# A change to a kernel

A Trainium2 kernel in raw Bass. Each change is traced through the code before it is run; then its result is given, and at the end why.

## The inputs

From the reference program:

~~~python
D_MODEL = 1024
BATCH = 1
SEQ = 512
DEPTH = 1
HG_HEADS = 4
HG_KDIM = 128
HG_VDIM = 128
HG_WIDTH = HG_HEADS * HG_KDIM
HG_CHUNK = 64
ATT_GROUPS = ((128, 1), (512, 4), (2048, 16))
ATT_HEADS_PER_GROUP = 4
ATT_HEAD_DIM = 128
N_ATT_HEADS = ATT_HEADS_PER_GROUP * len(ATT_GROUPS)
ATT_QKV_WIDTH = N_ATT_HEADS * ATT_HEAD_DIM
ATT_WIDTH = ATT_HEADS_PER_GROUP * ATT_HEAD_DIM
ATT_BLOCK = 128
ALIBI_MAX = 8.0
COL_WIDTHS = (HG_WIDTH, HG_WIDTH, HG_HEADS * HG_VDIM, HG_HEADS * HG_VDIM,
              ATT_QKV_WIDTH, ATT_QKV_WIDTH, ATT_QKV_WIDTH, D_MODEL, D_MODEL)
IN_COLS = sum(COL_WIDTHS)
D_FF = 2816
CONV_W = 3
N_MOD = 6
EPS = 1e-6
kernel_name = "hybrid_hgrn2_dilated_attn_convffn_adaln"
_drawn_inputs = setup_inputs
def setup_inputs(seed: int = 0) -> dict:
    key = jax.random.key(seed)
    ks = jax.random.split(key, 18)
    nrm = jax.random.normal
    f32 = jnp.float32
    D = D_MODEL
    return {
        "x": nrm(ks[0], (BATCH, SEQ, D), f32),
        "c": nrm(ks[1], (BATCH, D), f32),
        "w_ada": nrm(ks[2], (DEPTH, D, N_MOD * D), f32) * (0.5 * D ** -0.5),
        "b_ada": nrm(ks[3], (DEPTH, N_MOD * D), f32) * 0.01,
        "g_norm_mix": 1.0 + 0.02 * nrm(ks[4], (DEPTH, D), f32),
        "w_in": nrm(ks[5], (DEPTH, D, IN_COLS), f32) * D ** -0.5,
        "lb_logits": 0.1 * nrm(ks[6], (DEPTH + 1, HG_WIDTH), f32),
        "g_hg_norm": 1.0 + 0.02 * nrm(ks[7], (DEPTH, HG_HEADS, HG_VDIM), f32),
        "w_branch_a": nrm(ks[8], (DEPTH, HG_HEADS * HG_VDIM, D), f32) * (HG_HEADS * HG_VDIM) ** -0.5,
        "w_branch_b": nrm(ks[9], (DEPTH, ATT_WIDTH, D), f32) * ATT_WIDTH ** -0.5,
        "w_out": nrm(ks[10], (DEPTH, D, D), f32) * D ** -0.5,
        "g_norm_ffn": 1.0 + 0.02 * nrm(ks[11], (DEPTH, D), f32),
        "w_up": nrm(ks[12], (DEPTH, D, 2 * D_FF), f32) * D ** -0.5,
        "conv_w": nrm(ks[13], (DEPTH, CONV_W, D_FF), f32) * CONV_W ** -0.5,
        "conv_b": 0.01 * nrm(ks[14], (DEPTH, D_FF), f32),
        "w_down": nrm(ks[15], (DEPTH, D_FF, D), f32) * D_FF ** -0.5,
        "g_final": 1.0 + 0.02 * nrm(ks[16], (D,), f32),
    }
def setup_inputs(seed=0):
    import zlib
    import numpy as np
    out = dict(_drawn_inputs(seed))
    spreads = {}
    factors = {'b_ada': 3.143,
     'g_norm_mix': 4.412,
     'lb_logits': 8.0,
     'g_hg_norm': 7.074,
     'g_norm_ffn': 13.767,
     'conv_b': 39.059,
     'g_final': 8.287}
    for name, (base, spread) in spreads.items():
        noise = np.random.default_rng([zlib.crc32(name.encode()), seed]).standard_normal(out[name].shape)
        drawn = base * np.exp(spread * noise) if base else spread * noise
        out[name] = __import__('jax').numpy.asarray(drawn.astype(out[name].dtype))
    for name, factor in factors.items():
        out[name] = (out[name] * factor).astype(out[name].dtype)
    return out
~~~

## The kernel

This version passes the check below. Parts that the changes do not touch are left out, as marked.

~~~python
from contextlib import ExitStack
import numpy as np
import concourse.bass as bass
from concourse import mybir
F32 = mybir.dt.float32
F32R = mybir.dt.float32r
I8 = mybir.dt.int8
ALU = mybir.AluOpType
ACT = mybir.ActivationFunctionType
AX_X = mybir.AxisListType.X
P = 128
D = 1024
S = 512
KT = D // P
# ... lines 15 to 38 left out
U_UP = U_OUT + 4
# ... lines 40 to 45 left out
SLOT_DIAG = 4
SLOT_LEVEL = 6
SLOT_KDT, SLOT_UPD, SLOT_O, SLOT_SS = 12, 13, 15, 16
SLOT_STAT = U_PAIR + 3 * PAIRS + 2
# ... lines 50 to 56 stand in the diff
    _n = MOD_FIRST + sum(len(v) for v in MOD_UNITS.values())
    MOD_UNITS[_u] = tuple(range(_n, _n + (2 if _u in MOD_TWICE else 1)))
def pair(p):
    g = p // 2
# ... lines 61 to 63 left out
def plan_banks():
    uses, table, turn = [0] * 8, {}, {"gemm": 0, "small": 0, "rows": 0, "start": 0, "mod1": 0, "fourth": 0, "turn": 0}
    def use(name, pool):
        banks = {"gemm": (0, 1, 2), "small": (3, 4, 5, 6, 7), "rows": (2,), "start": (3, 4),
                 "mod1": (5,), "fourth": (7,),
# ... lines 69 to 73 left out
    use("cT", "mod1")
    use("vec", "rows")
    for k in range(KT):
        use(("xT", 0, k), "start")
    for j in range(KT // 2):
        use(("mod1", j), "mod1")
# ... lines 80 to 87 left out
    for half in range(2):
# ... lines 89 to 142 left out
BANKS = plan_banks()
# ... lines 144 to 151 left out
def layer_kernel(nc, x, c, w_ada, b_ada, g_norm_mix, w_in, lb_logits, g_hg_norm, w_branch_a, w_branch_b, w_out,
                 g_norm_ffn, w_up, conv_w, conv_b, w_down, g_final, out):
    with ExitStack() as ctx:
# ... lines 155 to 157 left out
        raw = [at(f"w_raw{i}", 120 + 8 * i, [P, 2048]) for i in range(2)]
        whi = [at(f"w_hi{i}", 136 + 8 * i, [P, 2048], F32R) for i in range(2)]
# ... lines 160 to 163 left out
        h_hi = at("h_hi", 168, [P, KT, S], F32R)
        h_lo = at("h_lo", 184, [P, KT, S], F32R)
        x_in = at("x_in", 0, [P, TT, D])
        xn_in = at("xn_in", 16, [P, TT, D])
        ada = [at(f"ada{j}", 32 + 16 * j, [P, KT, 512]) for j in range(KT // 2)]
        part = at("part", 96, [P, 2, 512])
# ... lines 170 to 221 left out
        B_ADA, G_MIX, G_FFN, G_HG, LB, N_VEC = 0, 48, 56, 64, 68, 76
        off = 200.0
        def small(name, cols, rows=P, dt=F32):
# ... lines 225 to 229 left out
        ones = small("ones", P)
# ... lines 231 to 235 left out
        vec_rows = small("vec_rows", P, N_VEC)
        conv_rows = small("conv_rows", P, 88)
# ... lines 238 to 241 left out
        csilu = small("csilu", 8)
# ... lines 243 to 261 left out
        bank = [ctx.enter_context(nc.psum_tensor(f"bank{i}", [P, 512], F32)) for i in range(8)]
        def sem(name):
            return ctx.enter_context(nc.semaphore(name))
        full = [sem(f"bank_full{b}") for b in range(8)]
        free = [sem(f"bank_free{b}") for b in range(8)]
        raw_in = [sem(f"raw_in{i}") for i in range(2)]
        hi_done = sem("hi_done")
# ... lines 269 to 275 left out
        ada_in = [[sem(f"ada_in{j}_{half}") for half in range(2)] for j in range(KT // 2)]
# ... lines 277 to 291 left out
        xn_done = [sem("xn_act"), sem("xn_dve")]
        xn2_done = [sem(f"xn_ffn_tile{t}") for t in range(TT)]
        h2_tmp_done, h2_hi_done = sem("h2_tmp_done"), sem("h2_hi_done")
# ... lines 295 to 302 stand in the diff
        f_done, logf_done = sem("f_done"), sem("logf_done")
        d1_done, e_done, z_done, p_done = sem("d1_done"), sem("e_done"), sem("z_done"), sem("p_done")
        eg_done, kdif_done, ke_done, kdec_done = sem("eg_done"), sem("kdif_done"), sem("ke_done"), sem("kdec_done")
# ... lines 306 to 320 left out
        def claim(eng, name):
            b, n = BANKS[name]
            if n:
                eng.wait_ge(free[b], n)
            return bank[b]
        def filled(ins, name):
            ins.then_inc(full[BANKS[name][0]], 1)
        def ready(eng, name):
            b, n = BANKS[name]
            eng.wait_ge(full[b], n + 1)
            return bank[b]
        def release(ins, name):
            ins.then_inc(free[BANKS[name][0]], 1)
        def evacuated(eng, name):
            b, n = BANKS[name]
            eng.wait_ge(free[b], n + 1)
        def h_part(k):
            return h_tmp[:, k % 4, :]
        HALF = [slice(0, S // 2), slice(S // 2, S)]
# ... lines 340 to 347 left out
        def cols_of(w, c0):
            return w[0][:, bass.ds(c0, 256)].rearrange("(k p) c -> p k c", p=P)
        def unit_source(u):
            if u < U_PAIR:
                return cols_of(w_in, 256 * u)
            if u < U_HG:
                p, what = divmod(u - U_PAIR, 3)
                return cols_of(w_in, (C_AQ, C_AK, C_AV)[what] + 256 * p)
            if u < U_GA:
                return cols_of(w_in, C_HG + 256 * (u - U_HG))
            if u < U_A:
                return cols_of(w_in, C_GATES + 256 * (u - U_GA))
# ... lines 360 to 362 left out
            return cols_of(w_out, 256 * (u - U_OUT))
# ... lines 364 to 367 left out
        def _(sp):
            def rows(dst, r0, src, n):
                sp.dma_start(dst[r0:r0 + n, :], src).then_inc(vec_in, 16)
            def load_unit(u, src, slot):
                sp.wait_ge(hi_done, u - 1)
                sp.wait_ge(lo_done, u - 1)
                width = src.shape[2]
                sp.dma_start(raw[slot][:, :].rearrange("p (k c) -> p k c", c=width), src).then_inc(raw_in[slot], 16)
# ... lines 376 to 398 stand in the diff
                if u == U_B + 2:
                    ready(sp, ("g", U_B - 1, 3))
                    sp.wait_ge(yblo_done, HEADS)
                    sp.dma_start(x1[:, :, :], x_tok).then_inc(x_again, 16)
                    sp.dma_start(gf_row[:, :], g_final.rearrange("(a d) -> a d", a=1).broadcast_to([P, D])).then_inc(gf_in, 16)
                if u >= 3:
                    load_unit(u, unit_source(u), u % 2)
                if u - 1 == MOD_SLOT:
                    ready(sp, ("o", HEADS - 1))
                for n in MOD_UNITS.get(u - 1, ()):
                    if n >= MOD_FIRST + 2:
                        sp.wait_ge(part_done, n - MOD_FIRST - 1)
                    sp.dma_start(ada2[n % 2][:, :, :], cols_of(w_ada, 256 * n)).then_inc(ada2_in[n % 2], 16)
            with sp.Fori(0, FT // 2) as i:
                load_unit(2 * i + U_UP, cols_of(w_up, i * 256), 0)
                load_unit(2 * i + U_UP + 1, cols_of(w_up, i * 256 + D_FF), 1)
            def down_rows(i):
                return w_down[0][bass.ds(i * 256, 256), :].rearrange("(k p) c -> p k c", p=P)
            with sp.Fori(0, FT // 4) as i:
# ... lines 418 to 420 left out
            for t in range(TT - 2):
                sp.wait_ge(y_done, t + 1)
                sp.dma_start(out_tok[:, t, :], x1[:, t, :]).then_inc(out_done, 16)
            for t, half in ((TT - 2, 1), (TT - 1, 0), (TT - 1, 1), (TT - 2, 0)):
                cols = slice(512 * half, 512 * half + 512)
                sp.wait_ge(y_last[2 * (t - TT + 2) + half], 1)
                sp.dma_start(out_tok[:, t, cols], x1[:, t, cols]).then_inc(out_done, 16)
            sp.wait_ge(out_done, 16 * (TT + 2))
        @block.gpsimd
        def _(pool):
# ... lines 431 to 440 left out
            link(pool.memset(ones[:, :], 1.0))
            link(pool.memset(mhalf[:, :], -0.5))
            pool.memset(epsc[:, :], EPS).then_inc(consts, 1)
            def inverse_root(first, n):
                cols = slice(first, first + n)
                link(pool.tensor_scalar(rstd[:, cols], ssq[:, cols], 1.0 / D, EPS, ALU.mult, ALU.add))
# ... lines 447 to 464 left out
                    pool.affine_select(out=m, in_=m, compare_op=ALU.is_ge, fill=0.0, base=half - 1,
                                       pattern=[[0, 4], [2 * half, nb], [0, half]],
                                       channel_multiplier=-1).then_inc(masks_done, 1)
# ... lines 468 to 474 stand in the diff
                                   ALU.subtract).then_inc(h2_lo_done[half][1], 1)
            def root2(t):
                pool.wait_ge(ssq_done, t + 1)
                pool.tensor_tensor(rstd[:, TT + t:TT + t + 1], ssq[:, TT + t:TT + t + 1], mhalf[:, 0:1],
                                   ALU.pow).then_inc(rstd_done, 1)
            def low_part(u, slot):
                pool.wait_ge(hi_done, u + 1)
                for i in range(4):
                    cols = slice(512 * i, 512 * i + 512)
                    ins = pool.tensor_tensor(wlo[slot][:, cols], raw[slot][:, cols], whi[slot][:, cols].bitcast(F32),
                                             ALU.subtract)
# ... lines 486 to 488 left out
            def low_share(j, u):
                cols = slice(512 * j, 512 * j + 512)
                if j < KT // 2 - 1:
                    pool.wait_ge(hi_share, 2 * j + u + 1)
                else:
                    pool.wait_ge(hi_done, u + 1)
                pool.tensor_tensor(wlo[u][:, cols], raw[u][:, cols], whi[u][:, cols].bitcast(F32),
                                   ALU.subtract).then_inc(lo_share if j < KT // 2 - 1 else lo_done, 1)
# ... lines 497 to 502 stand in the diff
            build_distances()
            for u, levels in ((3, (0,)), (4, (1, 2)), (5, (3, 4, 5))):
                low_part(u, u % 2)
# ... lines 506 to 524 left out
            def final_weight(t, cols):
                pool.wait_ge(x2_done, 2 * t + (2 if cols.stop == D else 1))
# ... lines 527 to 531 left out
            for t in range(TT - 2):
                final_weight(t, slice(0, D))
# ... lines 534 to 536 left out
                inverse_root(col, 1)
            final_weight(TT - 2, slice(512, D))
            last_root(TT - 2)
            final_weight(TT - 1, slice(0, 512))
# ... lines 541 to 558 stand in the diff
                act.wait_ge(mod1_done, j + 1)
# ... lines 560 to 566 stand in the diff
                    act.activation(h_hi[:, k, :], h_part(k), ACT.Copy).then_inc(h_hi_done, 1)
            def high_share(j, u):
                cols = slice(512 * j, 512 * j + 512)
                act.activation(whi[u][:, cols], raw[u][:, cols],
                               ACT.Copy).then_inc(hi_share if j < KT // 2 - 1 else hi_done, 1)
            act.wait_ge(consts, 1)
            act.activation(pick[:, :], ident[0:HEADS, 0:HEADS], ACT.Copy).then_inc(pick_done, 1)
# ... lines 574 to 577 left out
            act.wait_ge(rstd_done, 1)
            for t in range(TT - 1):
                act.activation(xn_in[:, t, :], x_in[:, t, :], ACT.Copy, scale=rstd[:, t:t + 1]).then_inc(xn_done[0], 1)
            for j in range(KT // 2):
# ... lines 582 to 589 stand in the diff
                    act.activation(lb[:, :], lbd[:, :], ACT.Sigmoid).then_inc(lb_done, 1)
            def small_results(u):
                if u == SLOT_DIAG:
                    act.wait_ge(f_done, HEADS)
# ... lines 594 to 603 left out
                if u == SLOT_KDT + 1:
                    b = ready(act, ("kdT", TT - 1))
                    release(act.activation(kd[:, TT - 1, :], b[:, :], ACT.Copy), ("kdT", TT - 1))
                if u == SLOT_O + 1:
                    for h in range(HEADS):
                        b = ready(act, ("o", h))
                        release(act.activation(o_sb[:, h, :], b[:, :], ACT.Copy), ("o", h))
# ... lines 611 to 635 left out
                if SLOT_BC < u <= SLOT_BC + HEADS:
                    h = u - SLOT_BC - 1
                    act.wait_ge(ybfull_done, h + 1)
                    act.activation(yb_hi[:, h, :], og[:, 0, h, :], ACT.Copy).then_inc(ybhi_done, 1)
                if u in (SLOT_ROW + 1, SLOT_ROW + 2):
# ... lines 641 to 643 left out
                    for i in range(2):
                        b = ready(act, ("row", w, i))
                        row = (g1_row, g2_row)[w]
                        release(act.activation(row[:, 512 * i:512 * i + 512], b[:, :], ACT.Copy), ("row", w, i))
# ... lines 648 to 681 left out
            def evacuate(u):
# ... lines 683 to 703 left out
                elif U_HG <= u < U_GA:
# ... lines 705 to 710 left out
                    for t in range(2):
                        h = 2 * (u - U_HG) + t
                        act.wait_ge(yfull_done, h + 1)
                        act.activation(ya_hi[:, h, :], yh[:, h, :], ACT.Copy).then_inc(yahi_done, 1)
# ... lines 715 to 721 left out
                elif U_B <= u < U_OUT:
                    if u == U_B:
                        act.wait_ge(yblo_done, HEADS)
                    for t in range(4):
                        f = 4 * (u - U_B) + t
                        act.wait_ge(mfull_done, f + 1)
                        act.activation(m_hi[:, f, :], sgb[:, f, :], ACT.Copy).then_inc(mhi_done, 1)
# ... lines 729 to 743 left out
            def high_h2(half, k):
# ... lines 745 to 750 left out
                act.activation(h_hi[:, k, HALF[half]], h2_part(half, k), ACT.Copy).then_inc(h2_hi_done, 1)
# ... lines 752 to 765 left out
            with act.Fori(0, FT // 2) as i:
                for t in range(2):
                    bk, n = BANKS[f"gate{t}"]
                    act.wait_ge(full[bk], i + (n + 1))
                    act.activation(conv[:, t, :], bank[bk][:, :], ACT.Identity,
                                   scale=CW[:, bass.ds(2 * i + (2 * FT + t), 1)],
                                   bias=CW[:, bass.ds(2 * i + (3 * FT + t), 1)]).then_inc(conv0_done, 1)
                high_part(0, 8 * (U_UP + 4) + 16 * i)
                for t in range(2):
                    bk, n = BANKS[f"gate{t}"]
                    act.wait_ge(free[bk], i + (n + 1))
                    act.activation(gelu[:, t, :], conv[:, t, :], ACT.Gelu_apprx_tanh).then_inc(gelu_done, 1)
                for t in range(2):
                    bk, n = BANKS[f"val{t}"]
                    act.wait_ge(free[bk], i + (n + 1))
                    act.activation(act_hi[:, bass.ds(2 * i + t, 1), :].rearrange("p a s -> p (a s)"), gelu[:, t, :],
                                   ACT.Copy).then_inc(ahi_done, 1)
                high_part(1, 8 * (U_UP + 4) + 16 * i)
            for u in range(U_DOWN + 2, N_UNITS):
                unit_high(u)
            def scaled_out(t, cols, landed):
                act.wait_ge(xg_done, t + 1)
                act.activation(x1[:, t, cols], xg[:, t, cols], ACT.Copy,
                               scale=rstd[:, 2 * TT + t:2 * TT + t + 1]).then_inc(landed, 1)
            def square(t, half):
                act.wait_ge(x2_done, 2 * t + half + 1)
                cols = slice(512 * half, 512 * half + 512)
                act.activation(squares[:, t, cols], x1[:, t, cols], ACT.Square,
                               accum_out=ssp[:, 2 * t + half:2 * t + half + 1]).then_inc(sq_done, 1)
            for t in range(TT):
                square(t, 0)
                if t == TT - 1:
                    act.wait_ge(rstd_done, 2 + TT + t - 1)
                    scaled_out(t - 1, slice(512, D), y_last[1])
                square(t, 1)
                if 0 < t < TT - 1:
                    act.wait_ge(rstd_done, 2 + TT + t - 1)
                    scaled_out(t - 1, slice(0, D), y_done)
            act.wait_ge(rstd_done, 2 + TT + TT - 1)
            scaled_out(TT - 1, slice(0, 512), y_last[2])
        @block.tensor
        def _(pe):
            def mm(o, lhsT, rhs, start=True, stop=True, **kw):
                return pe.matmul(o, lhsT, rhs, start=start, stop=stop, **kw)
# ... lines 810 to 813 left out
            b = claim(pe, "cT")
            filled(transpose(b[:, 0:KT], c_rows[:, :]), "cT")
            def vector_rows():
                pe.wait_ge(vec_in, 16 * 7)
                b = claim(pe, "vec")
                transpose(b[:, 0:N_VEC], vec_rows[:, :])
                filled(transpose(b[:, N_VEC:N_VEC + 88], conv_rows[:, :]), "vec")
            def modulation(b, col, n, sums):
                pe.wait_ge(part_done, n - MOD_FIRST + 1)
# ... lines 823 to 842 stand in the diff
                if k == 0:
                    pe.wait_ge(xn_done[0], TT - 1)
                    pe.wait_ge(xn_done[1], 1)
                for t in range(TT):
                    ins = transpose(b[:, t * P:(t + 1) * P], xn_in[:, t, k * P:(k + 1) * P])
                filled(ins, ("xT", 0, k))
            def unit_parts(u, slot, width):
                pe.wait_ge(lo_done, u + 1)
                return [w[slot][:, :].rearrange("p (k c) -> p k c", c=width) for w in (whi, wlo)]
            def three_passes(o, lhs, rhs, k, last_k, start=None, skip=False):
                for i, (a, bb) in enumerate(((0, 0), (0, 1), (1, 0))):
                    ins = mm(o, lhs[a], rhs[bb], start=(k == 0 and i == 0) if start is None else start and i == 0,
                             stop=k == last_k and i == 2, skip_group_check=skip)
                return ins
            def feature_tile(o, parts, c0, acts, kts=KT):
                for k in range(kts):
                    ins = three_passes(o, [w[:, k, c0:c0 + P] for w in parts], [a[:, k, :] for a in acts], k, kts - 1)
                return ins
            def token_tile(o, parts, acts, tokens, kts=range(KT)):
                for k in kts:
                    if acts[0] is m_hi:
                        pe.wait_ge(mlo_done, k + 1)
                    ins = three_passes(o, [tokens(a[:, k, :]) for a in acts], [w[:, k, :] for w in parts], k, KT - 1)
# ... lines 866 to 868 left out
            def turned(half):
                for j in range(KT // 2):
                    b = claim(pe, ("xT2", half, j))
# ... lines 872 to 876 left out
                    filled(ins, ("xT2", half, j))
            def first_two_tiles(u, width):
                slot = 2 if u == 2 else u % 2
                hi, lo = (w[slot][:, :].rearrange("p (k c) -> p k c", c=width) for w in (whi, wlo))
                tokens_out = tiles_of(u) == 4 and u < U_A
                a_hi, a_lo = (h_hi, h_lo) if u < U_A else (ya_hi, ya_lo) if u < U_B else (yb_hi, yb_lo)
                kts = KT if u < U_A else HEADS
                pe.wait_ge(hi_done, u + 1)
# ... lines 885 to 888 left out
                def one_pass(t, k, w, a, start, stop):
                    tile, o = slice(t * P, (t + 1) * P), bank[BANKS["g", u, t][0]]
                    if tokens_out:
                        return mm(o[:, 0:256], a[:, k, tile], w[:, k, :], start, stop, skip_group_check=True)
                    return mm(o[:, :], w[:, k, tile], a[:, k, :], start, stop, skip_group_check=True)
                for t in range(2):
                    claim(pe, ("g", u, t))
# ... lines 896 to 903 left out
            def products(u):
# ... lines 905 to 911 left out
                parts = unit_parts(u, 2 if u == 2 else u % 2, width)
# ... lines 913 to 948 left out
            def small(u):
# ... lines 950 to 976 left out
                if u in (SLOT_UPD, SLOT_UPD + 1):
                    for c in (range(4) if u == SLOT_UPD else range(4, NCHUNK - 1)):
                        t, rows = c // 2, slice(64 * (c % 2), 64 * (c % 2) + 64)
# ... lines 980 to 984 left out
                if u == SLOT_O:
# ... lines 986 to 990 left out
                    for h in range(HEADS):
                        b = claim(pe, ("o", h))
                        for t in range(TT):
                            tok = slice(t * P, (t + 1) * P)
                            mm(b[:, tok], hv[:, t, h * P:(h + 1) * P], scT[:, h, tok], start=t == 0, stop=False,
                               skip_group_check=True)
# ... lines 997 to 1007 left out
                for p in range(PAIRS):
# ... lines 1009 to 1023 left out
                    if u == s + 1:
                        for hh in range(2):
# ... lines 1026 to 1028 left out
                            for n in range(n_blocks):
                                j, col = block_bank(p, n)
                                ins = transpose(bb[j][:, col:col + P], prob[:, hh, n * P:(n + 1) * P])
                                if n == n_blocks - 1 or block_bank(p, n + 1)[0] != j:
                                    filled(ins, ("T", p, hh, j))
                    if u == s + 2:
# ... lines 1035 to 1040 left out
                        for hh in range(2):
                            b = claim(pe, ("O", p, hh))
# ... lines 1043 to 1045 left out
                            for n, (q, k) in enumerate(blocks):
                                first = n == 0 or blocks[n - 1][0] != q
                                last = n == len(blocks) - 1 or blocks[n + 1][0] != q
                                ins = mm(b[:, q * P:(q + 1) * P], va[:, k, hh * P:(hh + 1) * P],
                                         probT[:, hh, n * P:(n + 1) * P], first, last)
                            filled(ins, ("O", p, hh))
                if u in (SLOT_STAT, SLOT_STAT + 1):
                    name, src = (("mT", nmax), ("sT", ssum))[u - SLOT_STAT]
                    for g in range(NG):
                        b = claim(pe, (name, g))
# ... lines 1056 to 1058 left out
                        filled(ins, (name, g))
                if SLOT_BC <= u < SLOT_BC + HEADS:
# ... lines 1061 to 1063 left out
                    for g in range(NG):
                        b = claim(pe, ("bc", h, g))
                        rows = pick[:, h:h + 1].broadcast_to([HEADS, P])
                        mm(b[:, :], rows, wg_hi[:, g, :], stop=False)
                        filled(mm(b[:, :], rows, wg_lo[:, g, :], start=False), ("bc", h, g))
                if u in (SLOT_ROW, SLOT_ROW + 1):
                    w = u - SLOT_ROW
                    pe.wait_ge(gp_done, 1)
                    for i in range(2):
                        b = claim(pe, ("row", w, i))
# ... lines 1074 to 1076 left out
                        filled(ins, ("row", w, i))
                if u in MOD_UNITS:
                    b = claim(pe, ("mod2", u))
                    for i, n in enumerate(MOD_UNITS[u]):
                        ins = modulation(b, 2 * i, n, part2[n % 4])
                    filled(ins, ("mod2", u))
            def growing_products(j, u):
                if j < KT // 2 - 1:
                    pe.wait_ge(lo_share, 2 * j + u + 1)
# ... lines 1086 to 1106 stand in the diff
                    growing_products(j - 1, 1)
# ... lines 1108 to 1114 stand in the diff
                if u >= 2:
                    products(u)
                small(u)
            def two_banks(name):
                return [BANKS[f"{name}{t}"] for t in range(2)]
            def up_step(bks, parts, k, cols, last):
                for t, (bk, _) in enumerate(bks):
                    ins = three_passes(bank[bk][:, cols], [a[:, k, t * P:(t + 1) * P] for a in parts],
                                       [a[:, k, cols] for a in (h_hi, h_lo)], k, KT - 1, skip=True)
                    if k == KT - 1 and last:
                        ins.then_inc(full[bk], 1)
            def up_tiles(name, half, i):
                parts = unit_parts(2 * i + U_UP + half, half, 256)
                for bk, n in two_banks(name):
                    pe.wait_ge(free[bk], i + n)
                for k in range(KT):
                    up_step(two_banks(name), parts, k, slice(0, S), True)
            def first_values():
                hi, lo = (w[1][:, :].rearrange("p (k c) -> p k c", c=256) for w in (whi, wlo))
                pe.wait_ge(hi_done, U_UP + 2)
                for bk, n in two_banks("val"):
                    pe.wait_ge(free[bk], n)
                for k in range(KT):
                    for t, (bk, _) in enumerate(two_banks("val")):
                        for a in (h_hi, h_lo):
                            mm(bank[bk][:, :], hi[:, k, t * P:(t + 1) * P], a[:, k, :], k == 0 and a is h_hi, False,
                               skip_group_check=True)
                pe.wait_ge(lo_done, U_UP + 2)
                for t, (bk, _) in enumerate(two_banks("val")):
                    for k in range(KT):
                        ins = mm(bank[bk][:, :], lo[:, k, t * P:(t + 1) * P], h_hi[:, k, :], False, k == KT - 1,
                                 skip_group_check=True)
                    ins.then_inc(full[bk], 1)
            parts = unit_parts(U_UP, 0, 256)
            for bk, n in two_banks("gate"):
                pe.wait_ge(free[bk], n)
            for half in range(2):
                for k in range(KT):
                    h2_low_wait(pe, half, k)
                    up_step(two_banks("gate"), parts, k, HALF[half], half == 1)
# ... lines 1155 to 1160 left out
            for i in range(FT // 2):
                u = U_DOWN + i
                parts = unit_parts(u, u % 2, 1024)
                pe.wait_ge(alo_done, 2 * i + 2)
                for t in range(TT):
                    tok = slice(t * P, (t + 1) * P)
                    for half in range(2):
                        if i == 0:
                            claim(pe, ("y", t, half))
                        for kk in range(2):
                            k = 2 * i + kk
                            ins = three_passes(bank[2 * t + half][:, :], [a[:, k, tok] for a in (act_hi, act_lo)],
                                               [w[:, kk, half * 512:half * 512 + 512] for w in parts], k, FT - 1)
                        if i == FT // 2 - 1:
                            filled(ins, ("y", t, half))
# ... lines 1176 to 1178 left out
        def _(dve):
# ... lines 1180 to 1187 left out
            release(tt(csilu[:, :], csig[:, :], b[:, 0:KT], ALU.mult), "cT")
            evacuated(dve, "cT")
            n_part = [0, 0]
            def partial_sums(unit, sums):
                for k in range(KT):
                    dst = sums if k % 2 == 0 else unit[:, 1, :]
                    sc = csilu[:, k:k + 1]
# ... lines 1195 to 1198 left out
                        ins = ts(dst, unit[:, k, :], sc, None, ALU.mult)
                    ins.then_inc(part_chain[k % 2], 1)
                    n_part[k % 2] += 1
                for i in range(2):
# ... lines 1203 to 1227 stand in the diff
                tt(mod[:, cols], b[:, 0:2], vec[:, B_ADA + 2 * j:B_ADA + 2 * j + 2], ALU.add)
                release(tt(mod[:, scales], b[:, 2:4], vec[:, B_ADA + KT + 2 * j:B_ADA + KT + 2 * j + 2], ALU.add), ("mod1", j))
                evacuated(dve, ("mod1", j))
                stt(a1[:, cols], mod[:, scales], 1.0, vec[:, G_MIX + 2 * j:G_MIX + 2 * j + 2], ALU.add,
# ... lines 1232 to 1238 stand in the diff
                   ALU.subtract).then_inc(h2_lo_done[half][0], 1)
            dve.wait_ge(rstd_done, 1)
            t = TT - 1
            dve.wait_ge(x_in_s[t], 16)
            ts(xn_in[:, t, :], x_in[:, t, :], rstd[:, t:t + 1], None, ALU.mult).then_inc(xn_done[1], 1)
            for j in range(KT // 2):
                pair_sums(j)
                if j == 0:
                    b = ready(dve, "vec")
# ... lines 1248 to 1258 stand in the diff
                b = ready(dve, ("xT2", half, k // 2))
                if k >= 4:
                    h2_low_wait(dve, half, k - 4)
# ... lines 1262 to 1267 left out
            def small_results(u):
# ... lines 1269 to 1275 left out
                if u - 1 in MOD_UNITS:
                    units = MOD_UNITS[u - 1]
                    b = ready(dve, ("mod2", u - 1))
                    cols = slice(2 * units[0], 2 * units[-1] + 2)
                    release(tt(mod[:, cols], b[:, 0:2 * len(units)], vec[:, cols], ALU.add), ("mod2", u - 1))
                if u == max(MOD_UNITS) + 1:
                    for v in MOD_UNITS:
                        evacuated(dve, ("mod2", v))
                    stt(a2[:, :], mod[:, 32:40], 1.0, vec[:, G_FFN:G_FFN + 8], ALU.add, ALU.mult)
# ... lines 1285 to 1294 left out
                if u == SLOT_KDT:
# ... lines 1296 to 1299 left out
                    tt(dc, pc[:, :, CHUNK - 1:CHUNK].broadcast_to([P, HEADS * NCHUNK, CHUNK]), pc, ALU.subtract).then_inc(kdif_done, 1)
# ... lines 1301 to 1355 left out
            def level_factors(j):
# ... lines 1357 to 1364 left out
                tt(v["d"][:, :, 0, :], total, v["p"][:, :, 0, :], ALU.subtract).then_inc(d1_done, 1)
# ... lines 1366 to 1417 left out
            def group_weights():
# ... lines 1419 to 1436 left out
                tt(wg_lo[:, :, :], m_row[:, :, :], wg_hi[:, :, :].bitcast(F32), ALU.subtract).then_inc(crow_done, 1)
            def merge_groups(h):
# ... lines 1439 to 1446 left out
                tt(yb_lo[:, h, :], og[:, 0, h, :], yb_hi[:, h, :].bitcast(F32), ALU.subtract).then_inc(yblo_done, 1)
            def evacuate(u):
# ... lines 1449 to 1484 left out
                elif u < U_GA:
# ... lines 1486 to 1492 left out
                    for t in range(2):
                        h = 2 * (u - U_HG) + t
                        dve.wait_ge(yahi_done, h + 1)
                        tt(ya_lo[:, h, :], yh[:, h, :], ya_hi[:, h, :].bitcast(F32), ALU.subtract).then_inc(yalo_done, 1)
# ... lines 1497 to 1505 left out
                elif U_B <= u < U_OUT:
                    for t in range(4):
# ... lines 1508 to 1513 left out
                        tt(m_lo[:, f, :], sgb[:, f, :], m_hi[:, f, :].bitcast(F32), ALU.subtract).then_inc(mlo_done, 1)
# ... lines 1515 to 1581 left out
            with dve.Fori(0, FT // 2) as i:
# ... lines 1583 to 1592 left out
                for t in range(2):
# ... lines 1594 to 1596 left out
                    tt(gelu[:, t, :], gelu[:, t, :], bank[bk][:, :], ALU.mult).then_inc(free[bk], 1)
                for t in range(2):
# ... lines 1599 to 1601 left out
                    tt(lo, gelu[:, t, :], hi.bitcast(F32), ALU.subtract).then_inc(alo_done, 1)
# ... lines 1603 to 1646 left out
~~~

## The check

Each version is built for the chip and then run in the instruction-level simulator with its race detector on. The run must end, and the outputs must be finite and agree with the reference within bounds. A version can fail by a data race, a semaphore race, a deadlock, NaN or inf, wrong values, a read of memory that it has not written, or a refusal by the build. The simulator fills memory that was never written with NaN and refuses most reads of bytes that still belong to an earlier tile.

## Change 1, to the kernel above

~~~diff
--- before.py
+++ after.py
@@ -50,7 +50,6 @@
 SLOT_BC = SLOT_STAT + 3
 SLOT_ROW = U_A
 MOD_FIRST = 8
-PE_SLICES = (0, 2, 0, 0)
 MOD_SLOT, MOD_TWICE = 17, (19, 20, 22, 23, 26)
 MOD_UNITS = {}
 for _u in range(MOD_SLOT, MOD_SLOT + 11):
@@ -295,8 +294,7 @@
         h2_lo_done = [[sem(f"h2_lo_{eng}_half{half}") for eng in ("dve", "pool")] for half in range(2)]
         mean3_done = sem("mean3_done")
         h_hi_done = sem("h_hi_done")
-        h_lo_done = [sem("h_lo_even"), sem("h_lo_odd")]
-        h_lo_last = sem("h_lo_last")
+        h_lo_done = [sem(f"h_lo{k}") for k in range(KT)]
         ssp_done = sem("ssp_done")
         ssq_done = sem("ssq_done")
         sig_done = sem("sig_done")
@@ -376,23 +374,32 @@
             sp.dma_start(c_rows[:, :], c.rearrange("b (k p) -> (b k) p", p=P)).then_inc(c_in, 16)
             for t in range(TT):
                 sp.dma_start(x_in[:, t, :], x_tok[:, t, :]).then_inc(x_in_s[t], 16)
-            for j in range(KT // 2):
-                for half in range(2):
-                    ks = slice(4 * half, 4 * half + 4)
-                    for i in range(2):
-                        sp.dma_start(ada[j][:, ks, 256 * i:256 * i + 256],
-                                     cols_of(w_ada, D * i + 256 * j)[:, ks, :]).then_inc(ada_in[j][half], 16)
-                if j == 0:
-                    rows(vec_rows, B_ADA, b_ada.rearrange("l (k p) -> (l k) p", p=P), 48)
-                    rows(vec_rows, G_MIX, g_norm_mix.rearrange("l (k p) -> (l k) p", p=P), 8)
-                    rows(vec_rows, G_FFN, g_norm_ffn.rearrange("l (k p) -> (l k) p", p=P), 8)
-                    rows(vec_rows, G_HG, g_hg_norm.rearrange("l h p -> (l h) p"), 4)
-                    rows(vec_rows, LB, lb_logits.rearrange("l (k p) -> (l k) p", p=P), 8)
-                    rows(conv_rows, 0, conv_w.rearrange("l j (k p) -> (l j k) p", p=P), 66)
-                    rows(conv_rows, 66, conv_b.rearrange("l (k p) -> (l k) p", p=P), 22)
+            def ada_half(j, half):
+                ks = slice(4 * half, 4 * half + 4)
+                for i in range(2):
+                    sp.dma_start(ada[j][:, ks, 256 * i:256 * i + 256],
+                                 cols_of(w_ada, D * i + 256 * j)[:, ks, :]).then_inc(ada_in[j][half], 16)
+            def first_shares(j):
                 for u in range(2):
                     sp.dma_start(raw[u][:, 512 * j:512 * j + 512].rearrange("p (k c) -> p k c", c=256),
                                  unit_source(u)[:, 2 * j:2 * j + 2, :]).then_inc(share_in[j], 16)
+            for half in range(2):
+                ada_half(0, half)
+            rows(vec_rows, B_ADA, b_ada.rearrange("l (k p) -> (l k) p", p=P), 48)
+            rows(vec_rows, G_MIX, g_norm_mix.rearrange("l (k p) -> (l k) p", p=P), 8)
+            rows(vec_rows, G_FFN, g_norm_ffn.rearrange("l (k p) -> (l k) p", p=P), 8)
+            rows(vec_rows, G_HG, g_hg_norm.rearrange("l h p -> (l h) p"), 4)
+            rows(vec_rows, LB, lb_logits.rearrange("l (k p) -> (l k) p", p=P), 8)
+            rows(conv_rows, 0, conv_w.rearrange("l j (k p) -> (l j k) p", p=P), 66)
+            rows(conv_rows, 66, conv_b.rearrange("l (k p) -> (l k) p", p=P), 22)
+            first_shares(0)
+            for half in range(2):
+                ada_half(1, half)
+            for j in range(2, KT // 2):
+                ada_half(j, 0)
+                first_shares(j - 1)
+                ada_half(j, 1)
+            first_shares(KT // 2 - 1)
             ready(sp, ("mod1", 1))
             sp.dma_start(raw[2][:, :].rearrange("p (k c) -> p k c", c=256), unit_source(2)).then_inc(raw_in[0], 16)
             for u in range(U_UP):
@@ -468,7 +475,7 @@
             def low_h(k):
                 pool.wait_ge(h_hi_done, k + 1)
                 pool.tensor_tensor(h_lo[:, k, :], h_part(k), h_hi[:, k, :].bitcast(F32),
-                                   ALU.subtract).then_inc(h_lo_done[1], 1)
+                                   ALU.subtract).then_inc(h_lo_done[k], 1)
             def low_h2(half, k):
                 pool.wait_ge(h2_hi_done, half * KT + k + 1)
                 pool.tensor_tensor(h_lo[:, k, HALF[half]], h2_part(half, k), h_hi[:, k, HALF[half]].bitcast(F32),
@@ -497,6 +504,8 @@
             for j in range(KT // 2):
                 low_share(j, 0)
                 low_share(j, 1)
+                if 0 < j < KT // 2 - 1:
+                    low_h(2 * j)
                 if j < KT // 2 - 1:
                     low_h(2 * j + 1)
             low_part(2, 2)
@@ -541,18 +550,17 @@
             last_root(TT - 1)
         @block.scalar
         def _(act):
-            def high_part(slot, landed, bufs=None):
-                bufs = slot if bufs is None else bufs
+            def high_part(slot, landed):
                 act.wait_ge(raw_in[slot], landed - 16)
-                act.activation(whi[bufs][:, :], raw[bufs][:, :], ACT.Copy).then_inc(hi_done, 1)
+                act.activation(whi[slot][:, :], raw[slot][:, :], ACT.Copy).then_inc(hi_done, 1)
             def unit_high(u):
                 if u > U_DOWN + 1:
                     act.wait_ge(down_used, u - 1 - U_DOWN)
-                elif u == 2:
-                    ready(act, ("mod1", 2))
                 elif u > 2:
                     ready(act, ("g", u - 2, tiles_of(u - 2) - 1))
-                high_part(u % 2, 16 * (u // 2 + 1), 2 if u == 2 else None)
+                    if u == 3:
+                        act.wait_ge(hi_done, 3)
+                high_part(u % 2, 16 * (u // 2 + 1))
             b = ready(act, "cT")
             act.activation(csig[:, :], b[:, 0:KT], ACT.Sigmoid).then_inc(csig_done, 1)
             def first_h(j):
@@ -560,7 +568,7 @@
                 for k in (2 * j, 2 * j + 1):
                     b = ready(act, ("xT", 0, k))
                     if k >= 4:
-                        act.wait_ge(h_lo_done[k % 2], (k - 4) // 2 + 1)
+                        act.wait_ge(h_lo_done[k - 4], 1)
                     release(act.activation(h_part(k), b[:, :], ACT.Identity, scale=a1[:, k:k + 1],
                                            bias=mod[:, k:k + 1]), ("xT", 0, k))
                     evacuated(act, ("xT", 0, k))
@@ -582,8 +590,6 @@
                 act.wait_ge(share_in[j], 16 * 2)
                 high_share(j, 0)
                 high_share(j, 1)
-                if j == KT // 2 - 1:
-                    unit_high(2)
                 first_h(j)
                 if j == 0:
                     act.wait_ge(lbd_done, 1)
@@ -823,20 +829,11 @@
                 for t in range(2):
                     ins = mm(b[:, col + t:col + t + 1], sums[:, t * P:(t + 1) * P], ones[:, 0:1])
                 return ins
-            def own_slices(j):
+            def first_modulation(j):
                 b = claim(pe, ("mod1", j))
-                for k in range(PE_SLICES[j]):
-                    if k == 0:
-                        pe.wait_ge(ada_in[j][0], 16 * 2)
-                    for t in range(4):
-                        mm(b[:, t:t + 1], ada[j][:, k, t * P:(t + 1) * P], csilu[:, k:k + 1], k == 0 and t == 0, False,
-                           skip_group_check=True)
-            def first_modulation(j):
-                b = bank[BANKS["mod1", j][0]]
                 pe.wait_ge(pair_done, j + 1)
                 for t in range(4):
-                    ins = mm(b[:, t:t + 1], part[:, j % 2, t * P:(t + 1) * P], ones[:, 0:1], not PE_SLICES[j] and t == 0,
-                             True, skip_group_check=True)
+                    ins = mm(b[:, t:t + 1], part[:, j % 2, t * P:(t + 1) * P], ones[:, 0:1])
                 filled(ins, ("mod1", j))
             def transposed_x(k):
                 b = claim(pe, ("xT", 0, k))
@@ -1086,21 +1083,25 @@
                 else:
                     pe.wait_ge(lo_done, u + 1)
                 parts = [w[u][:, :].rearrange("p (k c) -> p k c", c=256) for w in (whi, wlo)]
-                for t in range(2):
-                    b = claim(pe, ("g", u, t)) if j == 0 else bank[BANKS["g", u, t][0]]
-                    for k in (2 * j, 2 * j + 1):
-                        if t == 0 and k == KT - 1:
-                            pe.wait_ge(h_lo_last, 1)
-                        elif t == 0:
-                            pe.wait_ge(h_lo_done[k % 2], k // 2 + 1)
-                        ins = three_passes(b[:, :], [w[:, k, t * P:(t + 1) * P] for w in parts],
-                                           [a[:, k, :] for a in (h_hi, h_lo)], k, KT - 1, skip=True)
-                    if j == KT // 2 - 1:
-                        filled(ins, ("g", u, t))
+                if j == 0:
+                    for t in range(2):
+                        claim(pe, ("g", u, t))
+                def both_tiles(k, w, a, stop):
+                    for t in range(2):
+                        o = bank[BANKS["g", u, t][0]]
+                        ins = mm(o[:, :], w[:, k, t * P:(t + 1) * P], a[:, k, :], k == 0 and w is parts[0] and a is h_hi, stop,
+                                 skip_group_check=True)
+                        if stop:
+                            filled(ins, ("g", u, t))
+                for k in (2 * j, 2 * j + 1):
+                    pe.wait_ge(h_hi_done, k + 1)
+                    both_tiles(k, parts[0], h_hi, False)
+                    both_tiles(k, parts[1], h_hi, False)
+                    pe.wait_ge(h_lo_done[k], 1)
+                    both_tiles(k, parts[0], h_lo, k == KT - 1)
             for k in range(2):
                 transposed_x(k)
             vector_rows()
-            own_slices(0)
             for j in range(KT // 2):
                 first_modulation(j)
                 if j:
@@ -1108,7 +1109,6 @@
                 if j < KT // 2 - 1:
                     for k in (2 * j + 2, 2 * j + 3):
                         transposed_x(k)
-                    own_slices(j + 1)
                 growing_products(j, 0)
             growing_products(KT // 2 - 1, 1)
             for u in range(U_UP):
@@ -1203,25 +1203,25 @@
                     dve.wait_ge(part_chain[i], n_part[i])
                 tt(sums, sums, unit[:, 1, :], ALU.add).then_inc(part_done, 1)
             def pair_sums(j):
-                acc, own = bank[6][:, :], PE_SLICES[j]
+                acc = bank[6][:, :]
                 if j:
                     dve.wait_ge(pair_done, j)
                 if j >= 2:
                     ready(dve, ("mod1", j - 2))
-                for k in range(own, KT):
-                    if k == own or k == 4:
+                for k in range(KT):
+                    if k % 4 == 0:
                         dve.wait_ge(ada_in[j][k // 4], 16 * 2)
                     sc = csilu[:, k:k + 1]
-                    if k == own:
+                    if k == 0:
                         link(ts(acc, ada[j][:, k, :], sc, None, ALU.mult))
                     elif k < KT - 1:
                         link(stt(acc, ada[j][:, k, :], sc, acc, ALU.mult, ALU.add))
                     else:
                         stt(part[:, j % 2, :], ada[j][:, k, :], sc, acc, ALU.mult, ALU.add).then_inc(pair_done, 1)
-                    if j and k == own + 1:
+                    if j == 1 and k == 1:
+                        low_h(0)
+                    if j > 1 and k == 1:
                         modulated(j - 1)
-                    if j and k == own + 3:
-                        low_h(2 * j - 2)
             def modulated(j):
                 b = ready(dve, ("mod1", j))
                 cols, scales = slice(2 * j, 2 * j + 2), slice(KT + 2 * j, KT + 2 * j + 2)
@@ -1232,7 +1232,7 @@
                     ALU.mult).then_inc(mod1_done, 1)
             def low_h(k):
                 dve.wait_ge(h_hi_done, k + 1)
-                tt(h_lo[:, k, :], h_part(k), h_hi[:, k, :].bitcast(F32), ALU.subtract).then_inc(h_lo_done[k % 2], 1)
+                tt(h_lo[:, k, :], h_part(k), h_hi[:, k, :].bitcast(F32), ALU.subtract).then_inc(h_lo_done[k], 1)
             def low_h2(half, k):
                 dve.wait_ge(h2_hi_done, half * KT + k + 1)
                 tt(h_lo[:, k, HALF[half]], h2_part(half, k), h_hi[:, k, HALF[half]].bitcast(F32),
@@ -1248,11 +1248,13 @@
                     link(dve.tensor_copy(vec[:, :], b[:, 0:N_VEC]))
                     release(dve.tensor_copy(convc[:, :], b[:, N_VEC:N_VEC + 88]), "vec")
                     tt(lbd[:, :], vec[:, LB:LB + 4], vec[:, LB + 4:LB + 8], ALU.subtract).then_inc(lbd_done, 1)
+                    modulated(0)
             modulated(KT // 2 - 1)
-            low_h(KT - 2)
-            k = KT - 1
-            dve.wait_ge(h_hi_done, k + 1)
-            tt(h_lo[:, k, :], h_part(k), h_hi[:, k, :].bitcast(F32), ALU.subtract).then_inc(h_lo_last, 1)
+            for k in (KT - 2, KT - 1):
+                low_h(k)
+            ready(dve, ("mod1", 2))
+            dve.wait_ge(raw_in[0], 16)
+            dve.tensor_copy(whi[2][:, :], raw[2][:, :]).then_inc(hi_done, 1)
             dve.wait_ge(lb_done, 1)
             link(ts(oml[:, :], lb[:, :], -1.0, 1.0, ALU.mult, ALU.add))
             def make_h2(half, k):
~~~

### Trace

1. Hunks in order.
 - `PE_SLICES` is removed.
 - `h_lo_done` becomes eight semaphores; `h_lo_last` goes.
 - SP reorders the `ada` and `raw` share DMAs.
 - Pool's `low_h` signals `h_lo_done[k]`; Pool also takes k=2 and k=4.
 - ACT: `high_part` loses `bufs`, the `u == 2` branch goes, unit 3 waits `hi_done` 3; `first_h` waits per k; the `unit_high(2)` call is dropped.
 - PE: `own_slices` is gone, `first_modulation` claims its bank and uses default start/stop; `growing_products` is reordered by pass.
 - DVE: `pair_sums` covers all eight slices; `low_h(0)` and `modulated` move; `whi[2]` is now written by `tensor_copy` with a `hi_done` increment.

2. SP counts. Each `ada_half(j, half)` issues two DMAs of 16 on `ada_in[j][half]`, and the DVE waits `16 * 2`. `first_shares` is called for 0, then for 1 (j=2) and 2 (j=3), then 3: each once, two DMAs on `share_in[j]`, and ACT waits `16 * 2`. Seven `rows` calls match `pe.wait_ge(vec_in, 16 * 7)`. None of these DMAs waits on anything, so the new order cannot block.

3. Does each `h_lo` row have exactly one writer? Pool: j=0 gives 1; j=1 gives 2, 3; j=2 gives 4, 5; j=3 none. DVE: 0 in `pair_sums(1)`, then 6, 7. All eight are covered, one increment each, so every wait for 1 has one possible source.

4. `h_part` holds four slots. ACT writes k=4 into slot 0 after `act.wait_ge(h_lo_done[k - 4], 1)`, that is after `low_h(0)` read it; `low_h` itself waits `h_hi_done` k+1, so the ACT copy out of the slot has ended too. k=7 waits `h_lo_done[3]`. The reuse closes for every k.

5. Is there a cycle in the first trips? DVE: `pair_sums(0)` raises `pair_done` to 1; then `vec`, then `modulated(0)`. PE has done `transposed_x(0)`, `(1)` and `vector_rows`, claims `mod1` 0 after `cT` is released, and fills it on `pair_done` 1. `mod1_done` reaches 1, ACT runs `first_h(0)`, `h_hi_done` is 1, then 2. DVE in `pair_sums(1)` at k=1 runs `low_h(0)`, whose wait is met by that. Because `modulated(0)` now precedes it, the wait does not depend on a later DVE instruction. Its inputs are ready: `vec` is written under `link`, and the csilu release is awaited by `evacuated(dve, "cT")`.

6. Middle trip. PE `growing_products(0, 0)` waits `lo_share` 1, `h_hi_done` 1, 2 and `h_lo_done[0]`, `[1]`. Next, `first_modulation(1)` claims the bank freed by `modulated(0)` and waits `pair_done` 2. DVE `pair_sums(2)` needs `mod1` 0, then at k=1 `modulated(1)` needs `mod1` 1, which PE fills with no later DVE result. ACT `first_h(1)` gives `h_hi_done` 3, 4; Pool, past `low_share(1, *)`, runs `low_h(2)` and `(3)`. Pool's wait needs only ACT instructions issued after `high_share(1, *)`, and ACT k=2, 3 need no `h_lo`. No cycle.

7. Last trip. Pool j=2 runs `low_h(4)`, `(5)`, needing ACT k=4, 5, which need `h_lo` 0 and 1. ACT then does `high_share(3, *)`, raising `hi_done` to 2, and `first_h(3)` waits `mod1_done` 4 from `modulated(3)`, placed before `low_h(6)`. PE fills `mod1` 3 before `growing_products(3, 0)`. k=6, 7 wait `h_lo` 2, 3. PE then gets `h_lo` 6, 7 from the DVE and `lo_done` 1, 2 from Pool. The chain ends.

8. Two engines now raise `hi_done`. Could the DVE's increment arrive as count 1 or 2 and release `low_share(3, 0)` early? The DVE reaches the copy after `low_h(7)`, which waits `h_hi_done` 8; ACT raised that after both share-3 copies. The PSUM page of the Trainium skill states that the ScalarE queue is strict FIFO, so counts 1 and 2 precede. The fourth increment, ACT's unit 3, is behind `act.wait_ge(hi_done, 3)`. Waits for 3 (Pool `low_part(2, 2)`, PE unit 2, SP unit 4) see only the DVE's.

9. Bytes of that copy. `raw[2]` arrives on `raw_in[0]`, the first 16; the DVE waits 16. The next DMA on it is unit 4, behind `sp.wait_ge(hi_done, u - 1)` = 3, so no other increment can meet the wait. ACT unit 4 waits 48-16=32, unit 3 waits 16 on `raw_in[1]`: unchanged counts. If `whi[2]` lies over `ada[2]`, the DVE's own reads are ended: `pair_sums(3)` waits `pair_done` 3, earlier stages are linked, and `ready(dve, ("mod1", 2))` follows. The removed ACT branch waited on the same `mod1` 2 and ran before `mod1` 3 was known, so `ada[3]` was no part of that guard. The placement line is left out. Is the writer legal? SBUF to SBUF, fp32 to F32R; the DVE already writes F32R outputs in `h_lo`. `low_part` subtracts whatever was rounded.

10. ACT loses `unit_high(2)`; the loop over later units is left out, but unit 2's old call was separate. The unit-3 wait needs the DVE's `whi[2]` copy, which follows the work of step 7 and waits for SP's DMA on `raw_in[0]`, none of it behind ACT unit 3. `lb_done` was signalled at j=0.

11. PE accumulation. For u=0, `both_tiles(0, parts[0], h_hi, False)` is the only call where `k == 0 and w is parts[0] and a is h_hi`; it starts each tile's bank once. Passes hi·hi, lo·hi, hi·lo all remain per k; stop and `filled` occur at k=7 on the last pass. For u=1 the same, with its own banks. Claims of both tiles move ahead of the first product; the banks can wait only on earlier users, and `vec` is released by the DVE without waiting on these products. Does dropping the merged `h_lo` wait expose `h_hi`? `pe.wait_ge(h_hi_done, k + 1)` stands before its first read; weights come under `lo_share` 2j+u+1 or `lo_done`.

12. `first_modulation`: four single matmuls with start each into columns 0 to 3 of one bank. By the PSUM page of the Trainium skill, `first_mm` clears bits and not data, and nothing later accumulates there, so columns 0 to 2 survive. `modulation` has the same shape. `part[:, j % 2]` is reused at j=2 behind `ready(dve, ("mod1", j - 2))`. `acc` now includes slices 0 and 1 for j=1, which the PE formerly added: the sum is whole, with every slice counted once.

13. Weighing. No removed name appears in printed lines. The riskiest access is the DVE's `whi[2]` copy with its shared `hi_done`; `low_h(7)`'s `h_hi_done` wait and ACT's wait for 3 order it. No fault was found; the forecast is a pass, with left-out users of `h_lo_done` as the residual risk.

Verdict before the run: it passes the check (chance of passing: 86 in 100).

### Result

The version passed the check.

## Why change 1 passed

A near version failed with a semaphore race:

~~~text
SemaphoreRace: Activation (I-733) increments semaphore 118:hi_done from 3 to 4 and is not ordered after SP (I-202)'s wait for it >= 3, which can be met by DVE (I-5936) (incremented it to 3) and also by this update: on hardware the wait may pass after either.
~~~

From that version to this one:

~~~diff
--- before.py
+++ after.py
@@ -559,4 +559,6 @@
                 elif u > 2:
                     ready(act, ("g", u - 2, tiles_of(u - 2) - 1))
+                    if u == 3:
+                        act.wait_ge(hi_done, 3)
                 high_part(u % 2, 16 * (u // 2 + 1))
             b = ready(act, "cT")
~~~

The riskiest spot is `hi_done`, which ACT alone raised for units 0 to 2 before the change. Now ACT's share copies give counts 1 and 2, the DVE's `dve.tensor_copy(whi[2][:, :], raw[2][:, :]).then_inc(hi_done, 1)` gives 3, and ACT's unit 3 gives 4.

The early side closes: the DVE's `low_h` for k=7 waits `h_hi_done` 8, which ACT raises after both share-3 copies. On the late side, `ready(act, ("g", u - 2, tiles_of(u - 2) - 1))` for unit 3 proves that `low_h(7)` ended, because PE's last products read it. The DVE copy comes after that, so only `act.wait_ge(hi_done, 3)` puts it before ACT's unit-3 increment.

The near version lacks that wait. Its message names ACT's increment from 3 to 4 and SP's wait for 3 (from `sp.wait_ge(hi_done, u - 1)`, likely for unit 4), which the DVE or ACT could meet. Had ACT come first, 3 would not mean that `whi[2]` was written; Pool's `low_part(2, 2)` and PE's unit 2 wait on the same count. That order was not run.

The message points to the deciding rule: an increment that a wait does not count, but that can also meet it, must be ordered after that wait or after the increments that it counts.

On a chip. No chip run of this version is shown, and a pass in the simulator leaves that open.

The trace in hindsight. The forecast was right. Step 8 decided it: it asked whether two engines raising `hi_done` could be confused, and closed both sides with `h_hi_done` 8 and `act.wait_ge(hi_done, 3)`. It did not show why the existing `ready(act, ("g", ...))` wait is too weak; the near version's run shows that. Step 9's placement of `whi[2]`, step 10's loop over later units and step 13's left-out users of `h_lo_done` rested on lines not printed; the pass settles them for this checker. Step 11 took the earlier users of the product banks from partly printed lines.

To carry over. When one increment of a counting semaphore moves to another engine, check that the old engine's next increment is ordered after every wait that counts the moved one and not it, or after the moved one by a wait that covers the moved instruction itself, not merely work issued before it.
